# A change to a kernel

A Trainium2 kernel in raw Bass. Each change is traced through the code before it is run; then its result is given, and at the end why.

## The inputs

From the reference program:

~~~python
D_MODEL = 1024
BATCH = 1
SEQ = 1024
DEPTH = 2
DEC_BATCH = 8
DEC_SEQ = 1
PAST_LEN = 1024
PAGE_SIZE = 128
N_POOL_LAYERS = DEPTH // 2
N_ATTN_LAYERS = DEPTH - N_POOL_LAYERS
POOL_WINDOWS = (2, 4, 8, 16)
POOL_GROUP_W = D_MODEL // len(POOL_WINDOWS)
POOL_HIST = max(POOL_WINDOWS) - 1
D_FF = 2816
CONV_W = 3
ATTN_GROUPS = ((128, 1), (512, 4), (2048, 16))
N_GROUPS = len(ATTN_GROUPS)
HEADS_PER_GROUP = 8
HEAD_DIM = 64
ROT_DIM = HEAD_DIM // 4
ROPE_THETA = 500000.0
ATTN_BLOCK = 128
NORM_EPS = 1e-6
NEG_INF = -1e30
kernel_name = "yoco_pool_dilated_decoder_step"
_drawn_inputs = setup_inputs
def setup_inputs(seed: int = 0) -> dict:
    key = jax.random.key(seed)
    ks = jax.random.split(key, 22)
    f32 = jnp.float32
    def nrm(k, shape, s):
        return jax.random.normal(k, shape, f32) * s
    qkv_w = N_GROUPS * HEADS_PER_GROUP * HEAD_DIM
    out_w = HEADS_PER_GROUP * HEAD_DIM
    kv_shape = lambda win: (DEC_BATCH, min(win, PAST_LEN), 2, HEADS_PER_GROUP, HEAD_DIM)
    return {
        'x_prompt': nrm(ks[0], (BATCH, SEQ, D_MODEL), 1.0),
        'x_sample': nrm(ks[1], (DEC_BATCH, DEC_SEQ, D_MODEL), 1.0),
        'state_pool': nrm(ks[2], (N_POOL_LAYERS, DEC_BATCH, POOL_HIST, D_MODEL), 1.0),
        'state_conv': nrm(ks[3], (DEPTH, DEC_BATCH, CONV_W - 1, 2 * D_FF), 1.0),
        'cache_kv_w128': nrm(ks[4], kv_shape(ATTN_GROUPS[0][0]), 1.0),
        'cache_kv_w512': nrm(ks[5], kv_shape(ATTN_GROUPS[1][0]), 1.0),
        'cache_kv_w2048': nrm(ks[6], kv_shape(ATTN_GROUPS[2][0]), 1.0),
        'g_pool': 1.0 + nrm(ks[7], (N_POOL_LAYERS, D_MODEL), 0.05),
        'w_pool': nrm(ks[8], (N_POOL_LAYERS, len(POOL_WINDOWS), POOL_GROUP_W, POOL_GROUP_W), POOL_GROUP_W ** -0.5),
        'pool_scale': 1.0 + nrm(ks[9], (N_POOL_LAYERS, D_MODEL), 0.05),
        'g_ffn': 1.0 + nrm(ks[10], (DEPTH, D_MODEL), 0.05),
        'w_up': nrm(ks[11], (DEPTH, D_MODEL, 2 * D_FF), D_MODEL ** -0.5),
        'conv_w': nrm(ks[12], (DEPTH, CONV_W, 2 * D_FF), CONV_W ** -0.5),
        'conv_b': nrm(ks[13], (DEPTH, 2 * D_FF), 0.01),
        'w_down': nrm(ks[14], (DEPTH, D_FF, D_MODEL), D_FF ** -0.5),
        'g_kv': 1.0 + nrm(ks[15], (D_MODEL,), 0.05),
        'w_kv': nrm(ks[16], (D_MODEL, 2 * qkv_w), D_MODEL ** -0.5),
        'k_gain': 1.0 + nrm(ks[17], (HEAD_DIM,), 0.05),
        'g_attn': 1.0 + nrm(ks[18], (N_ATTN_LAYERS, D_MODEL), 0.05),
        'w_q': nrm(ks[19], (N_ATTN_LAYERS, D_MODEL, qkv_w), D_MODEL ** -0.5),
        'q_gain': 1.0 + nrm(ks[20], (N_ATTN_LAYERS, HEAD_DIM), 0.05),
        'w_o': nrm(ks[21], (N_ATTN_LAYERS, out_w, D_MODEL), out_w ** -0.5),
    }
def setup_inputs(seed=0):
    import zlib
    import numpy as np
    out = dict(_drawn_inputs(seed))
    spreads = {}
    factors = {'conv_b': 6.611, 'g_attn': 8.0, 'q_gain': 8.0}
    for name, (base, spread) in spreads.items():
        noise = np.random.default_rng([zlib.crc32(name.encode()), seed]).standard_normal(out[name].shape)
        drawn = base * np.exp(spread * noise) if base else spread * noise
        out[name] = jnp.asarray(drawn.astype(out[name].dtype))
    for name, factor in factors.items():
        out[name] = (out[name] * factor).astype(out[name].dtype)
    return out
~~~

## The kernel

This version passes the check below. Parts that the changes do not touch are left out, as marked.

~~~python
from contextlib import ExitStack
import numpy as np
import concourse.bass as bass
import concourse.mybir as mybir
P = 128
D = 1024
T = 1024
NS = 8
N = T + NS
NC = 3
NW = N // NC
HN = N // 2
HB = HN // 2
KH = D // P // 2
KC = D // P
F = 2816
NF = F // P
# ... lines 18 to 22 left out
NP = NF // 2
BW = 144
WINDOWS = (2, 4, 8, 16)
GROUPS = 3
HEADS = 8
HD = 64
QW = HEADS * HD
# ... lines 30 to 43 left out
def build(nc, a, o):
    with ExitStack() as ctx:
# ... lines 46 to 49 left out
        ps = ctx.enter_context(nc.psum_tensor("ps", [P, 8, 512], F32))
# ... lines 51 to 54 left out
        ua = sb("ua", [P, 2 + N], F32, rx)
# ... lines 56 to 58 left out
        w24 = sb("w24", [P, 2, 1024], F32R, rx)
        w12 = sb("w12", [P, 2, 1024], F32R, rx)
# ... lines 61 to 74 left out
        utail = sb("utail", [P, 4, CT, NP])
# ... lines 76 to 97 left out
        dl = sb("dl", [P, 4, N], F32R, r1)
# ... lines 99 to 152 left out
        dwh, dwl = (tuple(t[:, i, h, :] for t in (wda, wdb) for i in range(2)) + tuple(b[:, i, :] for i in range(4))
                    for h, b in ((0, bwh), (1, bwl)))
        dxh, dxl = (tuple(t[:, i, :] for t in (a_, b) for i in range(4)) for a_, b in ((gdh, bxh), (gdl, bxl)))
# ... lines 156 to 204 left out
        qb = sb("qb", [P, 2, GROUPS, QW], F32, r2b)
        kc = sb("kc", [P, 3, QW], F32, r2b)
        vc = sb("vc", [P, GROUPS, QW], F32, r2b)
        prod = sb("prod", [P, 1, QW], F32, r2b)
# ... lines 209 to 215 left out
        pT = sq_flat[:, 520:520 + 3 * NS * 32]
# ... lines 217 to 266 left out
        PRODUCTS = ("P1", "P6", "P7", "P4", "P5", "P3", "P2")
        NSTEPS = 7 * NP
        FRESH = (0, 4, 6)
# ... lines 270 to 298 left out
        f_r, f_ct_pe, f_ct, f_ut, f_silu_ng, f_tap, f_hi, f_lo = (sem("f_" + n) for n in ("r", "ct_pe", "ct", "ut", "silu_ng", "tap", "hi", "lo"))
        f_s0h, f_s0l, f_sum, f_pr, f_cp, f_cs, f_rp, f_rc = (sem("f_" + n) for n in (
            "s0h", "s0l", "sum", "pr", "cp", "cs", "rp", "rc"))
        f_sums, f_ra = sem("f_sums"), sem("f_ra")
        f_a, f_b, f_conv, f_prod, f_kept = (sem("f_" + n) for n in ("a", "b", "conv", "prod", "kept"))
        sums_in = sem("sums_in")
        f_wd_in = [sem(f"f_wd_in{i}") for i in range(4)]
        f_dh, f_dl = sem("f_dh"), sem("f_dl")
        f_dn, f_fin, f_xa = sem("f_dn"), sem("f_fin"), sem("f_xa")
# ... lines 308 to 334 left out
        sm_vin = [sem(f"sm_vin{i}") for i in range(3)]
        sm_z = sem("sm_z")
        sm_p, sm_r = sem("sm_p"), sem("sm_r")
# ... lines 338 to 341 left out
        sm_o = sem("sm_o")
# ... lines 343 to 364 left out
        def three(w_hi, w_lo, m_hi, m_lo):
            return [(w_hi, m_hi), (w_hi, m_lo), (w_lo, m_hi)]
# ... lines 367 to 711 left out
        def pe_pool(pe):
            def pw(t, at):
                return t[:, 1 + at // 1024, at % 1024:at % 1024 + P]
            def windows(c):
# ... lines 716 to 725 left out
                for t in range(8):
# ... lines 727 to 733 left out
                    if t == 3:
                        pe.matmul(ps[:, b + 1, 0:halo], tok, band[:, k, w, P:P + halo], start=True, stop=False,
                                  skip_group_check=True)
# ... lines 737 to 747 left out
            def mix(d):
# ... lines 749 to 757 left out
                for k in range(2):
                    at = (2 * g + k) * 256 + e * P
                    parts += three(pw(wh, at), pw(wl, at), dh[:, (2 * g + k) % 4, :], dl[:, (2 * g + k) % 4, :])
# ... lines 761 to 779 left out
        def paired(L, i):
            return i == 6 or (L == 1 and i in (3, 5))
        def steps_before(L, i):
            return sum(NP - 2 if paired(L, j) else NP - 1 for j in range(i))
        def step_done(S, n):
            i, p = n // NP, n % NP
            if p < NP - 2 or (p == NP - 2 and not paired(S.L, i)):
                return (f_dn, S.dn + steps_before(S.L, i) + p + 1)
            return (f_fin, S.fin + KH * (i + 1))
        def slot_of(n):
            return 4 + n if n < 4 else n % 4
# ... lines 791 to 793 left out
        def product_done(S, f, name):
            if name == "P1":
                return S.pr + 1 if isinstance(f, int) and f == 0 else S.pr + 8 if isinstance(f, int) and f == 1 else 7 * f + (S.pr - 1)
# ... lines 797 to 803 stand in the diff
        def weights(S, f, name):
            return 4 * f + (S.lo - 4 + {"A11": 1, "s31": 2, "s24": 3, "A12": 4}[name])
# ... lines 806 to 808 left out
        AH, AL = slice(0, 512), slice(512, 1024)
        def bank2(b):
            return ps[:, b:b + 2, 0:HB]
        def cols2(t):
            return t.rearrange("p (c n) -> p c n", c=2)
        def sp_down(sp, L, S, n):
            i, p = n // NP, n % NP
            name, slot = PRODUCTS[i], slot_of(n)
            w = a["w_down"][L]
            r0, r1_ = slice(p * P, (p + 1) * P), slice((NP + p) * P, (NP + p + 1) * P)
            wsrc = {"P1": w[r0, AH], "P4": w[r1_, AL], "P2": w[r1_, AH]}.get(name)
            if wsrc is None:
                wsrc = wsum[L, {"P5": 0, "P6": 1, "P7": 2, "P3": 3}[name], r0, :]
            if name in ("P1", "P3", "P2"):
                xsrc = half(gs[L, p if name == "P1" else NP + p], 0 if name == "P3" else 1)
            else:
                xsrc = tsum[L, {"P5": 0, "P6": 1, "P7": 2, "P4": 3}[name], p]
            if n >= 4:
                sp.wait_ge(f_dl, S.dl + 2 * n - 6)
# ... lines 828 to 830 left out
                sp.wait_ge(f_lo, weights(S, NF - 1, "A12"))
            if i in (1, 3):
# ... lines 833 to 841 stand in the diff
        def sp_ffn(sp, L, S, begin, done):
            def up(f, part):
# ... lines 844 to 855 left out
            def keep(f):
                sp.wait_ge(f_prod, f + (S.prod + 1))
                sp.dma_start(gs[L, bass.ds(f, 1)].rearrange("o p n -> p (o n)"), cb[:, :]).then_inc(f_kept, 16)
                sp.wait_ge(f_silu_ng, 2 * f + (S.silu + 2))
                sp.dma_start(gneg[L, bass.ds(f, 1)].rearrange("o p n -> p (o n)"), gn[:, :]).then_inc(f_kept, 16)
# ... lines 861 to 880 left out
            sp.wait_ge(f_pr, product_done(S, NF - 1, "P1"))
# ... lines 882 to 889 left out
            for n in range(9, NSTEPS):
# ... lines 891 to 893 left out
                if n == NSTEPS - 8:
                    sp_conv_tails(sp, L)
                if n == 11:
                    sp.wait_ge(f_kept, S.kept + 32 * NF)
# ... lines 898 to 903 left out
        def act_w0(act, S, part):
            out, src, ready = {"A11": (w0a[:, 0, :], stage[:, 0, AH], (f_up_in[0], S.up_in + 32)),
# ... lines 906 to 908 left out
            act.wait_ge(*ready)
            nc.scalar.activation(out, src, ACT.Copy).then_inc(f_s0h, 1)
        def dve_low_w(v, out, src, hi, ready, signal):
            v.wait_ge(*ready)
# ... lines 913 to 921 left out
        def dve_s31(v, out):
            first = stage[:, :, :].rearrange("p s n -> p (s n)").rearrange("p (a n) -> p a n", n=1536)[:, :, 0:512]
            nc.vector.tensor_tensor(out.rearrange("p (a n) -> p a n", a=2), first,
                                    stage[:, 0, AL].unsqueeze(1).to_broadcast([P, 2, 512]), ALU.add).then_inc(f_sum, 1)
# ... lines 926 to 931 left out
        def dve_blocks(v, L):
# ... lines 933 to 970 left out
            nc.vector.memset(ua[:, 0:2], 0.0).then_inc(f_r, 1)
# ... lines 972 to 986 left out
        def act_copy_e1(act, S, f):
            act.wait_ge(f_pr, product_done(S, f, "P1"))
            if not (isinstance(f, int) and f == 0):
                act.wait_ge(f_cp, copied(S, f - 1, "C21"))
            nc.scalar.activation(bank2(2), bank2(0), ACT.Copy).then_inc(f_cp, 1)
        def act_copy_u2(act, S, f):
            act.wait_ge(f_pr, product_done(S, f, "P6"))
            if not (isinstance(f, int) and f == 0):
                act.wait_ge(f_cs, 2 * f + S.cs)
            nc.scalar.activation(cols2(half(acc, 0)), bank2(2), ACT.Copy).then_inc(f_cp, 1)
        def act_copy_c11(act, S, f):
            act.wait_ge(f_pr, product_done(S, f, "P2"))
            nc.scalar.activation(cols2(ua[:, 2:2 + HN]), bank2(0), ACT.Copy).then_inc(f_cp, 1)
        def act_copy_u3(act, S, f):
            act.wait_ge(f_pr, product_done(S, f, "P7"))
            nc.scalar.activation(cols2(half(acc, 1)), bank2(2), ACT.Copy).then_inc(f_cp, 1)
        def act_copy_c21(act, S, f):
            act.wait_ge(f_pr, product_done(S, f, "P4"))
            if not (isinstance(f, int) and f == 0):
                act.wait_ge(f_conv, 8 * f + S.conv)
            nc.scalar.activation(cols2(ub[:, 2:2 + HN]), bank2(2), ACT.Copy, scale=-1.0).then_inc(f_cp, 1)
        def act_high_w(act, out, src, ready):
            act.wait_ge(*ready)
            nc.scalar.activation(out, src, ACT.Copy).then_inc(f_hi, 1)
        def act_blocks(act, S, Sx):
# ... lines 1012 to 1019 left out
            nc.scalar.activation(w0a[:, 0, :], stage[:, 1, AL], ACT.Copy).then_inc(f_s0h, 1)
# ... lines 1021 to 1026 left out
            act.wait_ge(f_pr, product_done(S, 0, "P2"))
# ... lines 1028 to 1046 left out
        def pe_product(pe, S, w_hi, w_lo, b, bank, first, pre=None):
            hi, lo = blocks[b]
            parts = []
            for k in range(KH):
                cols = slice(k * P, (k + 1) * P)
                parts += three(w_hi[:, cols], w_lo[:, cols], hi[:, k, :], lo[:, k, :])
            for i, (w, m) in enumerate(parts):
                if pre and i % 3 == 0:
                    pe.wait_ge(*low_done(S.L, b, i // 3))
                for c in range(2):
                    mm = pe.matmul(ps[:, bank + c, 0:HB], w, m[:, c * HB:(c + 1) * HB], start=(first and i == 0),
                                   stop=(i == len(parts) - 1), skip_group_check=True)
            mm.then_inc(f_pr, 1)
        def pe_ffn(pe, L, S, Sx, done):
# ... lines 1061 to 1064 left out
            pe_product(pe, S, w0a[:, 0, :], w0a[:, 1, :], "B11", 0, True, True)
# ... lines 1066 to 1068 left out
            for c in range(2):
                mm = pe.matmul(ps[:, 2 + c, 0:HB], ident[:, :], cwT[:, 0:HB], start=True, stop=True)
            mm.then_inc(f_rp, 1)
            first0("s31")
            pe_product(pe, S, w31[:, 0, AL], w31[:, 1, AL], "T1", 4, True, True)
# ... lines 1074 to 1076 left out
            pe.wait_ge(f_cp, copied(S, 0, "e1"))
            pe_product(pe, S, wa[:, 0, :], wa[:, 1, :], "T2", 2, False, True)
            first0("A12")
            pe_product(pe, S, w0x[:, 0, :], w0x[:, 1, :], "B21", 0, False, True)
# ... lines 1081 to 1090 left out
            pe.wait_ge(f_cp, copied(S, 0, "u2"))
            pe_product(pe, S, w31[:, 0, AH], w31[:, 1, AH], "T3", 2, False, True)
            first0("s4")
            pe.wait_ge(f_cs, S.cs + 1)
            pe_product(pe, S, w0x[:, 0, :], w0x[:, 1, :], "B22", 4, False, True)
# ... lines 1096 to 1101 left out
            pe.wait_ge(f_cp, copied(S, 0, "U3"))
            pe_product(pe, S, w0a[:, 0, :], w0a[:, 1, :], "T4", 2, False, True)
            def p1(f):
                pe.wait_ge(f_lo, weights(S, f, "A11"))
                pe.wait_ge(f_cp, copied(S, f - 1, "C11"))
                pe_product(pe, S, wa[:, 0, :], wa[:, 1, :], "B11", 0, True)
# ... lines 1108 to 1111 left out
            def body(f, last, tails):
                pe.wait_ge(f_lo, weights(S, f, "s31"))
                pe.wait_ge(f_cs, 2 * f + S.cs)
                pe_product(pe, S, w31[:, 0, AL], w31[:, 1, AL], "T1", 4, True)
                pe.wait_ge(f_lo, weights(S, f, "s24"))
                pe.wait_ge(f_cp, copied(S, f, "e1"))
                pe_product(pe, S, w24[:, 0, AH], w24[:, 1, AH], "T2", 2, False)
                pe.wait_ge(f_lo, weights(S, f, "A12"))
                pe_product(pe, S, w12[:, 0, AH], w12[:, 1, AH], "B21", 0, False)
# ... lines 1121 to 1147 stand in the diff
                if i:
                    pe.wait_ge(f_xa, S.xa + KH * (i - 1) + d + 1)
                    if L == 1 and i in (4, 6):
                        result_copied(pe, RESULT_AT[i - 1], d)
                elif d < 2:
                    pe.wait_ge(f_cp, copied(S, NF - 1, "C21" if d else "C11"))
                elif d == 2:
                    pe.wait_ge(f_cs, S.cs + 2 * NF)
                else:
                    pe.wait_ge(f_ct, S.ct + 4)
            def step(n):
                i, p = n // NP, n % NP
                ready(n)
                for d in range(KH):
                    if p == 0:
                        free(i, d)
                    mm = one(n, d, p == NP - 1)
                    if p == NP - 1:
                        mm.then_inc(f_fin, 1)
                if p < NP - 1:
                    mm.then_inc(f_dn, 1)
            def last_two(i):
                n = NP * i + NP - 2
                ready(n)
                ready(n + 1)
                for d in range(KH):
                    one(n, d, False)
                    one(n + 1, d, True).then_inc(f_fin, 1)
                    if L == 1 and d >= 2:
                        pe_result(pe, RESULT_AT[i], d - 2)
# ... lines 1178 to 1196 stand in the diff
        TAILS = {(NF - 2, 0): (0,), (NF - 2, 1): (2,), (NF, 0): (1, 3)}
        TAIL_ORDER = [q for some in TAILS.values() for q in some]
        def kept_by(q):
            return max(2 * (i % NF) + i // NF + 1 for i in range(NP * q, NP * q + NP))
        def tail_out(q):
            i = TAIL_ORDER.index(q)
            return ps[0:CT * NP, 6 + i % 2, 0:P]
        def pe_conv_tails(pe, S, some):
            for q in some:
                i = TAIL_ORDER.index(q)
                pe.wait_ge(f_ut, S.ut + kept_by(q))
                if i >= 2:
                    pe.wait_ge(f_ct, S.ct + i - 1)
                pe.transpose(tail_out(q), utail[:, q, :, :].rearrange("p c j -> p (c j)"), ident[:, :]).then_inc(f_ct_pe, 1)
# ... lines 1211 to 1238 left out
        def dve_c22(v, S, f):
            v.wait_ge(f_cp, copied(S, f, "U3"))
            if not (isinstance(f, int) and f == 0):
                v.wait_ge(f_ut, 2 * f + S.ut)
                v.wait_ge(f_conv, 8 * f + S.conv)
            nc.vector.scalar_tensor_tensor(out=cols2(ub[:, 2 + HN:2 + N]), in0=bank2(4), scalar=-1.0, in1=cols2(half(acc, 1)),
                                           op0=ALU.mult, op1=ALU.subtract).then_inc(f_cs, 1)
        def dve_c12(v, S, f):
            v.wait_ge(f_pr, product_done(S, f, "P3"))
            nc.vector.tensor_tensor(cols2(ua[:, 2 + HN:2 + N]), bank2(4), cols2(half(acc, 0)), ALU.add).then_inc(f_cs, 1)
        def dve_norm(v, S, u, h, f):
            v.wait_ge(f_cp, copied(S, f, "C21" if h else "C11"))
            v.wait_ge(f_cs, 2 * f + (S.cs + 2 - h))
# ... lines 1252 to 1263 stand in the diff
                                           op0=ALU.mult, op1=ALU.add).then_inc(f_conv, 1)
            if t == 0:
                v.wait_ge(f_conv, 8 * f + (S.conv + own + 1))
            past = convh[:, bass.ds(f + h * NF, 1), L * 2 * NS + t:(L + 1) * 2 * NS:2].rearrange("p o s -> p (o s)")
            nc.vector.scalar_tensor_tensor(out=c[:, T:N], in0=past, scalar=w, in1=c[:, T:N],
                                           op0=ALU.mult, op1=ALU.add).then_inc(f_conv, 1)
        def dve_prod(v, S, f):
            v.wait_ge(f_silu_ng, 2 * f + (S.silu + 1))
            v.wait_ge(f_conv, 8 * f + (S.conv + 8))
            nc.vector.tensor_tensor(cb[:, :], ca[:, :], cb[:, :], ALU.mult).then_inc(f_prod, 1)
        def dve_ffn(v, L, S):
            def body(f, last):
                dve_norm(v, S, ua, 0, f - 1)
                dve_low_w(v, w24[:, 1, :], sq[:, 1, 0:1024], w24[:, 0, :], (f_hi, weights(S, f, "s24")), f_lo)
                dve_norm(v, S, ub, 1, f - 1)
# ... lines 1279 to 1314 stand in the diff
                v.wait_ge(f_pr, product_done(S, NF - 1, "P6"))
            v.wait_ge(f_dh, S.dh + 2 * n + 1)
            nc.vector.tensor_tensor(dwl[slot], dwr[slot], dwh[slot].bitcast(F32), ALU.subtract).then_inc(f_dl, 1)
            v.wait_ge(f_dh, S.dh + 2 * n + 2)
            if i == 1:
                ins = nc.vector.scalar_tensor_tensor(out=dxl[slot], in0=dxr[slot], scalar=-1.0, in1=dxh[slot].bitcast(F32),
                                                     op0=ALU.mult, op1=ALU.subtract)
            else:
                ins = nc.vector.tensor_tensor(dxl[slot], dxr[slot], dxh[slot].bitcast(F32), ALU.subtract)
            ins.then_inc(f_dl, 1)
# ... lines 1325 to 1331 stand in the diff
            v.wait_ge(f_fin, S.fin + KH * i + d + 1)
            if i < 4:
# ... lines 1334 to 1345 left out
        def pool_sums(q, L, S):
# ... lines 1347 to 1354 left out
            for it in range(SUM_ROUNDS):
                if it < NF:
                    q.wait_ge(f_kept, S.kept + 32 * (it + 1))
                if it < NF - 2:
                    q.wait_ge(f_up_in[1], S.up_in + 32 * min(it + 4, NF))
                else:
                    q.wait_ge(f_dl, S.dl + 2 * (2, 12, 15, 18, 24, 30, 36)[it - NF + 2])
                if it or L:
                    q.wait_ge(sums_in, summed(L, it - 1))
                for lag in W_LAGS:
# ... lines 1365 to 1367 left out
                    if lag == 0:
                        copy(s1, a1[:, AL])
                        copy(s3, a1[:, AH])
                    elif lag == 1:
                        add(s1, a2[:, AL])
                        add(s3, a1[:, AL])
# ... lines 1374 to 1400 left out
        def act_split_quad(act, S, Sx, i, d):
            j = KH * QUADS[i] + d
            act.wait_ge(f_xa, S.xa + KH * i + d + 1)
            if j == 0:
                act.wait_ge(f_cs, S.cs + 2 * NF)
# ... lines 1406 to 1424 left out
                        g.wait_ge(split_acc, Sx.acc + added(j - 1))
                    nc.gpsimd.tensor_tensor(half(acc, h), half(acc, h), half(sq[:, d % 2, 0:N], h), ALU.add).then_inc(split_acc, 1)
# ... lines 1427 to 1433 stand in the diff
                        copy_result(act, r, 0)
# ... lines 1435 to 1440 left out
        def split_quads_at(e, S, n, split_quad):
            for i in (3, 4, 5):
                d = n - NP * (i + 1) - 3
# ... lines 1444 to 1450 stand in the diff
                        continue
# ... lines 1452 to 1459 left out
        def act_ffn(act, L, S):
            def tap(f, h, late):
                c, u = (cb, ub) if h else (ca, ua)
# ... lines 1463 to 1476 stand in the diff
                nc.scalar.activation(gn[:, :], half(cb, h), ACT.Copy, scale=-1.0).then_inc(f_silu_ng, 1)
            def body(f, last, tails, h=1):
                act_copy_c21(act, S, f - 1)
                act_copy_e1(act, S, f)
                act_high_w(act, w12[:, 0, :], stage[:, 1, :], (f_up_in[1], 32 * f + (S.up_in + 32)))
                tap(f - 1, 0, h)
                tap(f - 1, 1, h)
# ... lines 1484 to 1494 stand in the diff
                    act_high_w(act, w31[:, 0, :], sq[:, 0, 0:1024], (f_sum, sums_of(S, f + 1, "s31")))
                    negated(f - 1, h)
                    act.wait_ge(f_pr, product_done(S, f, "P3"))
                    act_high_w(act, w24[:, 0, :], sq[:, 1, 0:1024], (f_sum, sums_of(S, f + 1, "s4")))
# ... lines 1499 to 1506 stand in the diff
                body(f, False, ((), ()), 0)
            with act.Fori(NP + 1, NF - 2) as f:
                body(f, False, ((), ()))
            for f in range(NF - 2, NF):
# ... lines 1511 to 1520 stand in the diff
            return slice((KH * D1 + d) * P, (KH * D1 + d + 1) * P)
        def result_copies(r, d):
            out = []
            for c, parts in enumerate(RESULTS[r]):
# ... lines 1525 to 1530 left out
        def pe_result(pe, r, d):
            pe.wait_ge(f_xa, ffn[1].xa + KH * (3, 5, 6)[r] + d + 1)
            for c, parts in enumerate(RESULTS[r]):
                for D1, tiles in parts:
                    for k, t in enumerate(tiles):
# ... lines 1536 to 1551 left out
        STORES = sum(2 * (len(p) + (r != 1)) for r, p in enumerate(RESULTS))
        def store_result(e, r, d):
            for i in (d - 1, d):
                result_copied(e, r, i)
            for parts in RESULTS[r]:
                for D1, tiles in parts:
                    cols = slice((KH * D1 + d - 1) * P, (KH * D1 + d + 1) * P)
                    e.dma_start(o["y_prompt"][0][tiles[0] * P:(tiles[-1] + 1) * P, cols].rearrange("(i p) n -> p i n", p=P),
                                yst[:, tiles[0]:tiles[-1] + 1, cols]).then_inc(y_out, 16)
            if r != 1:
                D1 = 1 if r == 0 else 0
                cols = slice((KH * D1 + d - 1) * P, (KH * D1 + d + 1) * P)
                e.dma_start(o["y_sample"][:, 0, cols], yst[0:NS, 8, cols]).then_inc(y_out, 16)
# ... lines 1565 to 1572 left out
        def sp_project(sp):
# ... lines 1574 to 1579 left out
            def body(g, last):
                for u in range(3):
                    for t in range(9):
# ... lines 1583 to 1593 left out
                        if last and u != 1:
                            kept = o["kv_w2048_prompt"][0, rows] if t < 8 else o["kv_w2048_sample"][:, 0]
# ... lines 1596 to 1602 left out
            for m, n in ((1, NSTEPS - 1), (0, NSTEPS), (2, NSTEPS)):
                sp.wait_ge(f_dl, S.dl + 2 * n)
# ... lines 1605 to 1615 left out
        def first_pieces(e, act, some):
            S = ffn[0]
            e.wait_ge(f_kept, S.kept + 32 * NF)
            for m in some:
                pj_piece(e, 0, m, act)
        def pj_piece(e, g, m, act):
# ... lines 1622 to 1627 left out
            for i in range(2):
# ... lines 1629 to 1631 left out
                elif act and m >= 6:
                    U, last = (n - 12) // KC, (n - 12) % KC
                    e.wait_ge(*((pj_pe, 27 * g + 9 * (U + 1)) if last == KC - 1 else (pj_half, 21 * g + (7 * U + last + 1))))
# ... lines 1635 to 1679 left out
        def dve_project(v):
# ... lines 1681 to 1694 left out
            def body(g, last):
                for u in range(3):
                    for t in range(9):
# ... lines 1698 to 1706 left out
                        v.wait_ge(rows_out[b], 144 * g + 16 * (J + 1 + (min(J, 3) + max(J - 6, 0) if last else 0)))
# ... lines 1708 to 1808 left out
        STEPS = [(0, n, 0, n > 0) for n in range(8)] + [(1, n, r, n > 0) for r in range(4) for n in range(2)] + \
# ... lines 1810 to 1812 left out
        def tile_rows(src, s):
            g, n, r, _ = STEPS[s]
# ... lines 1815 to 1830 left out
        KEYS = (P, P, 64)
        CACHES = ("cache_kv_w128", "cache_kv_w512", "cache_kv_w2048")
        ST = 3 * NS
        H_SC, H_NEW, H_SM = 3, 28, 33
        WIN = (128, 512, T)
        KV_PARTS = [(g, r, min(P, N - r), name) for g, name in enumerate(("kv_w128", "kv_w512"))
# ... lines 1837 to 1847 left out
        def sp_attention(sp):
# ... lines 1849 to 1859 left out
            def load_sample(n):
                s, g = n // 3, n % 3
                if g == 0:
                    if s >= 2:
                        sp.wait_ge(sm_p, n - 3)
                    sp.dma_start(qb[:, s % 2, :, :], qs[:, T + s, :].partition_broadcast(P)).then_inc(sm_q[s % 2], 16)
                if n >= 3:
                    sp.wait_ge(sm_p, n - 2)
                sp.dma_start(kc[0:KEYS[g], n % 3, :], a[CACHES[g]][s, ::DIL[g], 0].rearrange(
# ... lines 1869 to 1879 left out
            for s in range(NSTEP + 3):
# ... lines 1881 to 1886 left out
                for n in (2 * s - 4, 2 * s - 3):
                    if 0 <= n < ST:
                        load_sample(n)
                if 4 <= s < 4 + len(KV_PARTS):
                    g, first, rows, name = KV_PARTS[s - 4]
                    dst = (o[name + "_prompt"][0] if first < T else o[name + "_sample"][:, 0]).rearrange("t c h e -> t c (h e)")
                    at = first - (T - WIN[g]) if first < T else 0
# ... lines 1894 to 1901 stand in the diff
                    for k in range(3):
                        load_wo(sp, k)
        def values_of(s, g):
# ... lines 1905 to 1920 stand in the diff
            for part, dst in tile_rows(os_[STEPS[s][0]], s):
                e.dma_start(dst, osb[part, s % 3, :]).then_inc(rows_out[s % 3], 16)
# ... lines 1923 to 1940 left out
        def pe_attention(pe):
# ... lines 1942 to 1953 left out
            def scores(i):
# ... lines 1955 to 1967 left out
                for pair in range(2):
                    for w, slot in enumerate(slots):
                        for odd in range(2):
                            part = slice(64 * odd, 64 * odd + 64)
                            hp = 2 * half + pair
                            at = pair * span(i) + w * P
                            mm = pe.matmul(ps[:, b + odd, at:at + P], qT[part, s % 2, hp * P:(hp + 1) * P],
                                           kT[part, slot, hp * P:(hp + 1) * P], start=False, stop=True,
                                           skip_group_check=True)
# ... lines 1977 to 1986 left out
            def outputs(i):
# ... lines 1988 to 1992 left out
                for j in range(4):
                    h = 4 * (i % 2) + j
                    tiles = [s - 1, s] if wide(i) else [s]
                    for w, tile in enumerate(tiles):
                        n = j * len(tiles) + w
                        v = kv_tile(tile)[:, QW + h // 2 * P:QW + (h // 2 + 1) * P]
# ... lines 1999 to 2014 stand in the diff
                if i // 2 + 1 < NSTEP:
                    (turn_k if i % 2 else turn_q)(i // 2 + 1)
# ... lines 2017 to 2020 left out
                if i == H_SM:
                    pe.wait_ge(at_pb, wides(NH - 1))
                    pe.wait_ge(sm_r, ST)
                    pe.wait_ge(sm_new, 9)
                    for g in range(GROUPS):
                        pe.transpose(ps[0:64, 5, g * P:g * P + KEYS[g]], sc[0:KEYS[g], g * 64:(g + 1) * 64],
                                     ident[0:KEYS[g], 0:KEYS[g]])
# ... lines 2028 to 2031 left out
                if i == H_SM + 2:
                    pe.wait_ge(sm_st, 3)
                    for g in range(GROUPS):
                        mm = pe.transpose(ps[0:KEYS[g], 5, g * 64:(g + 1) * 64], sall[:, g * P:g * P + KEYS[g]],
                                          ident[0:64, 0:64])
# ... lines 2037 to 2047 stand in the diff
                nc.vector.tensor_copy(kT[:, s % 3, :] if k else qT[:, s % 2, :], ps[:, 7, :]).then_inc(at_tc, 1)
# ... lines 2049 to 2064 left out
            for i in range(NH + 2):
# ... lines 2066 to 2073 left out
                if 0 <= i - H_SC < ST:
# ... lines 2075 to 2077 left out
                    nc.vector.tensor_reduce(sc[0:KEYS[g], g * 64 + s * 8:g * 64 + s * 8 + 8],
                                            prod[0:KEYS[g], 0, :].rearrange("p (h e) -> p h e", h=HEADS), AX.X,
                                            ALU.add).then_inc(sm_r, 1)
                if 0 <= i - H_NEW <= GROUPS:
                    dve_new_keys(v, i - H_NEW)
                if i == H_SM:
                    v.wait_ge(sm_pe, 1)
                    nc.vector.tensor_reduce(stat[:, 0:1], ps[0:64, 5, 0:SK], AX.X, ALU.max, negate=True).then_inc(sm_st, 1)
                if i == H_SM + 1:
# ... lines 2087 to 2094 left out
                                            ALU.mult).then_inc(sm_st, 1)
                if i == H_SM + 2:
# ... lines 2097 to 2109 stand in the diff
            if g < GROUPS:
                if g == 0:
# ... lines 2112 to 2125 left out
        def dve_sample_probs(v):
            v.wait_ge(sm_pe, 3)
            v.wait_ge(sm_z, 1)
            for part, g0, g1 in ((P, 0, 2), (64, 2, 3)):
                nc.vector.tensor_copy(pT[0:part, g0 * 256:g1 * 256].rearrange("p (s w) -> p s w", w=32)[:, :, 0:HEADS],
# ... lines 2131 to 2142 left out
        def act_attention(act):
            for i in range(NH + 2):
# ... lines 2145 to 2159 left out
                if i == H_SM:
# ... lines 2161 to 2163 left out
        def pool_attention(q):
            q.wait_ge(pj_r, 5 * 18 * GROUPS)
            q.wait_ge(pj_s, 1 + 7 * 18 * GROUPS)
            nc.gpsimd.memset(pT, 0.0).then_inc(sm_z, 1)
            for n in range(ST):
# ... lines 2169 to 2172 left out
                wait(q, sm_r, n)
# ... lines 2174 to 2194 left out
        def dve_merge(v):
# ... lines 2196 to 2248 left out
            for t in range(8):
# ... lines 2250 to 2252 left out
                if t == 0:
                    dve_diagonal(v, 1)
# ... lines 2255 to 2294 left out
        def act_merge(act):
# ... lines 2296 to 2311 left out
                nc.scalar.activation(oTh[:, :, T:N], ps[:, 5, 0:4 * NS].rearrange("p (c s) -> p c s", c=4),
                                     ACT.Copy).then_inc(sm_fh, 1)
# ... lines 2314 to 2320 stand in the diff
                exps(t)
# ... lines 2322 to 2335 left out
            for i, d in enumerate(XORDER[1]):
# ... lines 2337 to 2355 left out
        def pe_merge(pe):
            def wo_parts(d):
                parts = []
                for k in range(4):
                    parts += three(woh[:, k, d * P:(d + 1) * P], wol[:, k, d * P:(d + 1) * P], oTh[:, k, :], oTl[:, k, :])
                return parts
            def columns(d, chunks, bank0):
                parts = wo_parts(d)
                for i, (w, m) in enumerate(parts):
                    for n, c in enumerate(chunks):
# ... lines 2366 to 2368 left out
            def turn(t):
# ... lines 2370 to 2373 left out
                for c in range(4):
                    cols = slice(c * P, (c + 1) * P)
                    out = ps[:, turn_bank(t), cols]
                    pe.matmul(out, ot[:, t % 2, 0, cols], ident[:, :], start=True, stop=False)
                    mm = pe.matmul(out, om[:, t % 4, 1, cols], ident[:, :], start=False, stop=True)
# ... lines 2379 to 2381 left out
            for t in range(8):
# ... lines 2383 to 2387 left out
                if t == 1:
                    pe.wait_ge(sm_st, 14)
                    for c in range(4):
                        cols = slice(c * P, (c + 1) * P)
# ... lines 2392 to 2405 left out
        def _(sp):
# ... lines 2407 to 2425 left out
        def _(g):
# ... lines 2427 to 2434 left out
        def _(act):
# ... lines 2436 to 2452 left out
        def _(pe):
# ... lines 2454 to 2463 left out
        def _(v):
# ... lines 2465 to 2540 left out
~~~

## The check

Each version is built for the chip and then run in the instruction-level simulator with its race detector on. The run must end, and the outputs must be finite and agree with the reference within bounds. A version can fail by a data race, a semaphore race, a deadlock, NaN or inf, wrong values, a read of memory that it has not written, or a refusal by the build. The simulator fills memory that was never written with NaN and refuses most reads of bytes that still belong to an earlier tile.

## Change 1, to the kernel above

~~~diff
--- before.py
+++ after.py
@@ -797,7 +797,7 @@
             if isinstance(f, int) and f == 0:
                 return S.pr + {"P5": 2, "P6": 3, "P2": 4, "P7": 5, "P3": 6, "P4": 7}[name]
             if isinstance(f, int) and f == NF - 1 and name in ("P3", "P4"):
-                return S.pr + 7 * f + {"P3": 6, "P4": 7}[name]
+                return S.pr + 7 * f + {"P4": 6, "P3": 7}[name]
             return 7 * f + (S.pr + {"P5": 2, "P6": 3, "P2": 4, "P7": 5, "P3": 7, "P4": 8}[name])
         def copied(S, f, name):
             return 5 * f + (S.cp + {"e1": 1, "u2": 2, "C11": 3, "U3": 4, "C21": 5}[name])
@@ -833,9 +833,9 @@
                 sp.wait_ge(sums_in, summed(L, max(NP + p + 1, W_ROUND[p] + 3) if i == 1 else NP + p + 5))
             sp.dma_start(dwr[slot], wsrc).then_inc(f_wd_in[n % 4], 16)
             if n == 5:
-                sp.wait_ge(f_b, S.ab + NF)
+                sp.wait_ge(f_a, S.ab + NF)
             if n == 7:
-                sp.wait_ge(f_pr, product_done(S, NF - 1, "P4"))
+                sp.wait_ge(f_pr, product_done(S, NF - 1, "P3"))
             if i == 0:
                 sp.wait_ge(f_kept, S.kept + 32 * (p + 1))
             sp.dma_start(dxr[slot], xsrc).then_inc(f_wd_in[n % 4], 16)
@@ -1121,27 +1121,37 @@
                 pe_conv_tails(pe, S, tails[0])
                 pe.wait_ge(f_cp, copied(S, f, "u2"))
                 pe_product(pe, S, w31[:, 0, AH], w31[:, 1, AH], "T3", 2, False)
-                if not last:
+                if last:
+                    pe.wait_ge(f_dl, S.dl + 2)
+                    pe.wait_ge(f_cp, copied(S, f, "C11"))
+                    pe_down_part(pe, 0, 0, False)
+                    pe.wait_ge(f_cp, copied(S, f, "U3"))
+                    pe_product(pe, S, w12[:, 0, AL], w12[:, 1, AL], "T4", 2, False)
+                    pe.wait_ge(f_cs, 2 * f + (S.cs + 1))
+                    pe_product(pe, S, w24[:, 0, AL], w24[:, 1, AL], "B22", 4, False)
+                else:
                     p1(f + 1)
-                pe.wait_ge(f_cs, 2 * f + (S.cs + 1))
-                pe_product(pe, S, w24[:, 0, AL], w24[:, 1, AL], "B22", 4, False)
-                pe_conv_tails(pe, S, tails[1])
-                pe.wait_ge(f_cp, copied(S, f, "U3"))
-                pe_product(pe, S, w12[:, 0, AL], w12[:, 1, AL], "T4", 2, False)
+                    pe.wait_ge(f_cs, 2 * f + (S.cs + 1))
+                    pe_product(pe, S, w24[:, 0, AL], w24[:, 1, AL], "B22", 4, False)
+                    pe_conv_tails(pe, S, tails[1])
+                    pe.wait_ge(f_cp, copied(S, f, "U3"))
+                    pe_product(pe, S, w12[:, 0, AL], w12[:, 1, AL], "T4", 2, False)
             body(1, False, ((), ()))
             with pe.Fori(2, NF - 2) as f:
                 body(f, False, ((), ()))
             for f in range(NF - 2, NF):
                 body(f, f == NF - 1, [TAILS.get((f, h), ()) for h in range(2)])
+        def pe_down_part(pe, n, d, last):
+            i, p, slot = n // NP, n % NP, slot_of(n)
+            cols = slice(d * P, (d + 1) * P)
+            for j, (w, m) in enumerate(three(dwh[slot][:, cols], dwl[slot][:, cols], dxh[slot], dxl[slot])):
+                for c in range(2):
+                    mm = pe.matmul(ps[:, 2 * d + c, 0:HB], w, m[:, c * HB:(c + 1) * HB],
+                                   start=(i in FRESH and p == 0 and j == 0), stop=(last and j == 2), skip_group_check=True)
+            return mm
         def pe_down(pe, L, S):
             def one(n, d, last):
-                i, p, slot = n // NP, n % NP, slot_of(n)
-                cols = slice(d * P, (d + 1) * P)
-                for j, (w, m) in enumerate(three(dwh[slot][:, cols], dwl[slot][:, cols], dxh[slot], dxl[slot])):
-                    for c in range(2):
-                        mm = pe.matmul(ps[:, 2 * d + c, 0:HB], w, m[:, c * HB:(c + 1) * HB],
-                                       start=(i in FRESH and p == 0 and j == 0), stop=(last and j == 2), skip_group_check=True)
-                return mm
+                return pe_down_part(pe, n, d, last)
             def ready(n):
                 pe.wait_ge(f_dl, S.dl + 2 * n + 2)
             def free(i, d):
@@ -1178,19 +1188,21 @@
                 if L == 1:
                     for d in range(2, KH):
                         pe_result(pe, RESULT_AT[i], d)
-            ready(0)
-            for d in range(3):
+            for d in range(1, 3):
                 free(0, d)
                 one(0, d, False)
             ready(1)
             for d in range(3):
                 one(1, d, False)
             pe_conv_tails(pe, S, TAILS[NF, 0])
+            ready(2)
+            for d in range(3):
+                one(2, d, False)
             free(0, 3)
-            one(0, 3, False).then_inc(f_dn, 1)
-            one(1, 3, False).then_inc(f_dn, 1)
+            for n in range(3):
+                one(n, 3, False).then_inc(f_dn, 1)
             for i in range(7):
-                for p in range(2 if i == 0 else 0, NP - 2 if paired(L, i) else NP):
+                for p in range(3 if i == 0 else 0, NP - 2 if paired(L, i) else NP):
                     step(NP * i + p)
                 if paired(L, i):
                     last_two(i)
@@ -1252,12 +1264,12 @@
             if isinstance(f, int) and f == 0:
                 v.wait_ge(f_rc, S.rc + 3)
             nc.vector.tensor_tensor(u[:, 2:2 + N], u[:, 2:2 + N], rb[:, :], ALU.mult).then_inc(f_b if h else f_a, 1)
-        def dve_tap(v, L, S, f, h, t):
+        def dve_tap(v, L, S, f, h, t, gate_first=False):
             c, u = (cb, ub) if h else (ca, ua)
-            own = 2 * h if t == 1 else 1 + 2 * h
+            own = 1 + (4 * (1 - h) if gate_first else 2 * h)
             w = cwT[:, bass.ds(f + ((L * 3 + t) * 2 * NF + h * NF), 1)]
             if t == 1:
-                v.wait_ge(f_tap, 2 * f + (S.tap + 1 + h))
+                v.wait_ge(f_tap, 2 * f + (S.tap + (2 - h if gate_first else 1 + h)))
             else:
                 v.wait_ge(f_conv, 8 * f + (S.conv + own))
             nc.vector.scalar_tensor_tensor(out=c[:, 0:T], in0=u[:, t:t + T], scalar=w, in1=c[:, 0:T],
@@ -1279,36 +1291,40 @@
                 dve_low_w(v, w12[:, 1, :], stage[:, 1, :], w12[:, 0, :], (f_hi, weights(S, f, "A12")), f_lo)
                 dve_tap(v, L, S, f - 1, 0, 1)
                 dve_tap(v, L, S, f - 1, 1, 1)
+                if last:
+                    dve_down(v, S, 0)
                 dve_tap(v, L, S, f - 1, 0, 0)
                 if not last:
                     dve_low_w(v, wa[:, 1, :], stage[:, 0, AH], wa[:, 0, :], (f_hi, weights(S, f + 1, "A11")), f_lo)
                 dve_tap(v, L, S, f - 1, 1, 0)
                 if not last:
                     dve_w_s31(v, S, f + 1)
-                else:
-                    dve_down(v, S, 0)
                 dve_c22(v, S, f)
                 dve_prod(v, S, f - 1)
                 if not last:
                     dve_w_low31(v, S, f + 1)
                     dve_w_s24(v, S, f + 1)
+                    dve_c12(v, S, f)
                 else:
                     dve_down(v, S, 1)
-                dve_c12(v, S, f)
             body(1, False)
             with v.Fori(2, NF - 1) as f:
                 body(f, False)
             body(NF - 1, True)
             f = NF - 1
-            dve_norm(v, S, ua, 0, f)
             dve_norm(v, S, ub, 1, f)
             dve_down(v, S, 2)
-            dve_tap(v, L, S, f, 0, 1)
-            dve_tap(v, L, S, f, 1, 1)
+            dve_c12(v, S, f)
+            dve_norm(v, S, ua, 0, f)
+            dve_tap(v, L, S, f, 1, 1, True)
             dve_down(v, S, 3)
-            dve_tap(v, L, S, f, 0, 0)
-            dve_tap(v, L, S, f, 1, 0)
+            dve_tap(v, L, S, f, 1, 0, True)
+            dve_tap(v, L, S, f, 0, 1, True)
+            dve_down(v, S, 4)
+            dve_tap(v, L, S, f, 0, 0, True)
+            dve_down(v, S, 5)
             dve_prod(v, S, f)
+            dve_down(v, S, 6)
         def dve_down(v, S, n):
             i, slot = n // NP, slot_of(n)
             if n < 4:
@@ -1325,7 +1341,7 @@
         def act_down(act, S, n):
             i, slot = n // NP, slot_of(n)
             act.wait_ge(f_wd_in[n % 4], S.wd_in[n % 4] + 32 * (n // 4) + 32)
-            act.wait_ge(*((f_pr, product_done(S, NF - 1, "P5" if n < 4 else "P4")) if n < 8 else step_done(S, n - 4)))
+            act.wait_ge(*((f_pr, product_done(S, NF - 1, "P5" if n < 4 else "P3")) if n < 8 else step_done(S, n - 4)))
             nc.scalar.activation(dwh[slot], dwr[slot], ACT.Copy).then_inc(f_dh, 1)
             nc.scalar.activation(dxh[slot], dxr[slot], ACT.Copy, scale=-1.0 if i == 1 else 1.0).then_inc(f_dh, 1)
         def add_x(v, S, i, d):
@@ -1427,7 +1443,7 @@
         def adds_after(S, i):
             return NP * (i + 1) + (1 if paired(S.L, i) else 2)
         def act_downs(act, S):
-            for n in range(4, NSTEPS):
+            for n in range(7, NSTEPS):
                 act_down(act, S, n)
                 for i, r in RESULT_AT.items():
                     if S.L == 1 and n == adds_after(S, i):
@@ -1444,7 +1460,7 @@
                 if 0 <= d < KH:
                     split_quad(e, S, split[1], i, d)
         def dve_downs(v, S):
-            for n in range(4, NSTEPS):
+            for n in range(7, NSTEPS):
                 dve_down(v, S, n)
                 for i in range(6):
                     if n != adds_after(S, i):
@@ -1463,14 +1479,15 @@
                 act.wait_ge(f_b if h else f_a, f + (S.ab + 1))
                 if not (isinstance(f, int) and f == 0):
                     act.wait_ge(f_prod, f + S.prod)
-                    act.wait_ge(f_kept, 32 * f + S.kept)
+                    if h:
+                        act.wait_ge(f_kept, 32 * f + S.kept)
                 nc.scalar.activation(c[:, :], u[:, 2:2 + N], ACT.Identity,
                                      bias=cbT[:, bass.ds(f + (L * 2 * NF + h * NF), 1)],
                                      scale=cwT[:, bass.ds(f + ((L * 3 + 2) * 2 * NF + h * NF), 1)]).then_inc(f_tap, 1)
                 nc.scalar.activation(utail[:, 2 * h + late, :, bass.ds(f - NP * late, 1)].rearrange("p c o -> p (c o)"),
                                      u[:, T:2 + N], ACT.Copy).then_inc(f_ut, 1)
-            def silu(f):
-                act.wait_ge(f_conv, 8 * f + (S.conv + 6))
+            def silu(f, taps=6):
+                act.wait_ge(f_conv, 8 * f + (S.conv + taps))
                 nc.scalar.activation(ca[:, :], ca[:, :], ACT.Silu).then_inc(f_silu_ng, 1)
             def negated(f, h):
                 act.wait_ge(f_prod, f + (S.prod + 1))
@@ -1484,11 +1501,11 @@
                 act_copy_u2(act, S, f)
                 if not last:
                     act_high_w(act, wa[:, 0, :], stage[:, 0, AH], (f_up_in[0], 32 * f + (S.up_in + 64)))
+                else:
+                    act_down(act, S, 0)
                 act.wait_ge(f_conv, 8 * f + (S.conv - 2))
                 act_copy_c11(act, S, f)
                 silu(f - 1)
-                if last:
-                    act_down(act, S, 0)
                 act_conv_tails(act, L, S, tails[0])
                 act_copy_u3(act, S, f)
                 if not last:
@@ -1499,8 +1516,6 @@
                 else:
                     act_down(act, S, 1)
                     negated(f - 1, 1)
-                    act_down(act, S, 2)
-                    act_down(act, S, 3)
                 act_conv_tails(act, L, S, tails[1])
             body(1, False, ((), ()), 0)
             with act.Fori(2, NP + 1) as f:
@@ -1511,10 +1526,15 @@
                 body(f, f == NF - 1, [TAILS.get((f, h), ()) for h in range(2)])
             f = NF - 1
             act_copy_c21(act, S, f)
+            act_down(act, S, 2)
+            tap(f, 1, 1)
+            act_down(act, S, 3)
             tap(f, 0, 1)
-            tap(f, 1, 1)
             act_conv_tails(act, L, S, TAILS[NF, 0])
-            silu(f)
+            act_down(act, S, 4)
+            silu(f, 8)
+            act_down(act, S, 5)
+            act_down(act, S, 6)
             negated(f, 1)
         RESULTS = ([[(1, (5, 6, 7))]], [[(1, (0, 1, 2, 3))], [(0, (0, 1, 2, 3))]], [[(0, (4, 5, 6, 7))], [(1, (4,))]])
         def result_cols(D1, d):
@@ -1894,8 +1914,9 @@
                     sp.dma_start(dst[at:at + rows], kvs[g, first:first + rows]).then_inc(out_w, 16)
                 if s == 17:
                     sp.wait_ge(sm_p, ST)
+                    sp.wait_ge(sm_r, ST)
                     sp.dma_start(diag, a["diag"]).then_inc(in_diag, 16)
-                for n in {11: [4], 12: [5], 13: [6], 14: [7], 17: [0], 18: [1], 19: [2], 20: [3]}.get(s, []):
+                for n in {11: [4], 12: [5], 13: [6], 14: [7], 17: [0, 1], 18: [2, 3]}.get(s, []):
                     load_v(sp, n)
                 if s == NSTEP:
                     sp.wait_ge(sm_st, 12)
@@ -1905,16 +1926,15 @@
             if s >= 4:
                 j = GROUPS * (s - 4) + g
                 return vlate0[:, j, :] if j < 8 else vlate1[:, j - 8, :]
-            return vc[:, g, :] if s % 3 == 0 else qb[:, s % 3 - 1, g, :]
+            if s == 3:
+                return (kc[:, 1, :], kc[:, 2, :], prod[:, 0, :])[g]
+            return vc[:, g, :] if s == 0 else qb[:, s - 1, g, :]
         def load_v(e, s):
-            if s == 3:
-                e.wait_ge(sm_o, 3)
             for g in range(GROUPS):
                 e.dma_start(values_of(s, g)[0:KEYS[g], :], a[CACHES[g]][s, ::DIL[g], 1].rearrange(
                     "t h e -> t (h e)")).then_inc(sm_vin[s % 3], 16)
-        def value_step(i):
-            n = i - H_SM - 3
-            return {0: 0, 1: 1, 2: 2, 3: 3}.get(n), 0 if n == 4 else None
+        VALUES_AT = {40: (0, 0), 41: (0, 1), 42: (0, 2), 44: (1, 0), 45: (1, 1), 46: (1, 2)}
+        DIAGONAL_AT = 43
         def store_o(e, s):
             e.wait_ge(at_oc, 2 * s + 2)
             e.wait_ge(at_e, 2 * s + 2)
@@ -1999,16 +2019,19 @@
                         mm = pe.matmul(ps[:, 6, j * P:(j + 1) * P], probT[:, i % 2, n * P:(n + 1) * P], v,
                                        start=(w == 0), stop=(w == len(tiles) - 1))
                 mm.then_inc(at_o, 1)
-            def values(s):
-                pe.wait_ge(sm_vin[s % 3], 48 * (2 if s == 0 else 3 if s % 3 < 2 else 2))
-                if s == 0:
+            def values(four, g):
+                if four == 0 and g == 0:
+                    for i in range(3):
+                        pe.wait_ge(sm_vin[i], 48 * (3, 3, 2)[i])
                     pe.wait_ge(sm_st, 7)
-                if s == 4:
+                if four == 1 and g == 0:
                     pe.wait_ge(sm_st, 13)
-                for g in range(GROUPS):
-                    pe.matmul(ps[32 * (s % 4):32 * (s % 4) + 32, 5, :],
-                              pT[0:KEYS[g], (g * NS + s) * 32:(g * NS + s + 1) * 32], values_of(s, g)[0:KEYS[g], :],
-                              start=(g == 0), stop=(g == GROUPS - 1), tile_position=(0, 32 * (s % 4))).then_inc(sm_o, 1)
+                for j in range(4):
+                    s = 4 * four + j
+                    mm = pe.matmul(ps[32 * j:32 * j + 32, 5, :],
+                                   pT[0:KEYS[g], (g * NS + s) * 32:(g * NS + s + 1) * 32], values_of(s, g)[0:KEYS[g], :],
+                                   start=(g == 0), stop=(g == GROUPS - 1), tile_position=(0, 32 * j), skip_group_check=True)
+                mm.then_inc(sm_o, 1)
             for i in range(NH + 2):
                 if i < NH:
                     scores(i)
@@ -2037,11 +2060,8 @@
                     mm.then_inc(sm_pe, 1)
                     pe.wait_ge(sm_st, 4)
                     pe.matmul(ps[0:NS, 5, 448:472], sel8, an, start=True, stop=True).then_inc(sm_pe, 1)
-                sample, _ = value_step(i)
-                if sample is not None:
-                    values(sample)
-            for sample in range(4, NS):
-                values(sample)
+                if i in VALUES_AT:
+                    values(*VALUES_AT[i])
         def dve_attention(v):
             def turned(s, k):
                 v.wait_ge(at_tp, 2 * s + 1 + k)
@@ -2097,13 +2117,12 @@
                     dve_sample_probs(v)
                 if 0 <= i - H_SM - 3 < GROUPS:
                     dve_new_values(v, i - H_SM - 3)
-                _, four = value_step(i)
-                if four is not None:
+                if i == DIAGONAL_AT:
                     v.wait_ge(in_diag, 16)
                     v.wait_ge(sm_st, 12)
-                    dve_diagonal(v, four)
+                    dve_diagonal(v, 0)
         def dve_diagonal(v, four):
-            v.wait_ge(sm_o, 12 * (four + 1))
+            v.wait_ge(sm_o, GROUPS * (four + 1))
             nc.vector.tensor_tensor((om1, om2)[four], ps[:, 5, :], diag, ALU.mult).then_inc(sm_st, 1)
         def dve_new_keys(v, g):
             tmp = om1[0:NS, :]
@@ -2314,7 +2333,7 @@
             def split_wo(k):
                 act.wait_ge(piece_in[k % 3], 64 * GROUPS + 16 * (k // 3 + 1))
                 nc.scalar.activation(woh[:, k, :], stage[:, k % 3, :], ACT.Copy).then_inc(wo_h, 1)
-            act.wait_ge(sm_o, 12)
+            act.wait_ge(sm_o, GROUPS)
             for k in range(3):
                 split_wo(k)
             for t in range(8):
~~~

### Trace

1. The hunks in order.
 - `product_done`: for f=NF-1, P4 becomes 6 and P3 becomes 7.
 - `sp_down`: at n=5 the wait moves from `f_b` to `f_a`; at n=7 from P4 to P3.
 - `pe_ffn` body: the last trip runs down part (0,0) in banks 0-1, then T4 in banks 2-3, then B22 in banks 4-5.
 - `pe_down_part` is lifted out of `pe_down`; the prologue now takes n=0..2.
 - `dve_tap` gains `gate_first`; `dve_ffn` moves c12, the norms, the taps and downs 0..6.
 - `act_down` waits P3 for n=4..7; the later down loops start at 7.
 - Act `tap` keeps the `f_kept` wait for h=1 only; `silu` gets `taps`; the last act sequence runs tap(f,1) before tap(f,0).
 - Attention: sample values are regrouped by four and by g, with s=3 values in `kc` and `prod`; `sm_o` counts 3 per four; the diagonal and `load_v` timing change.

2. Product numbering. PE in the last trip issues P5, P6, P2, P7, then T4 (P4), then B22 (P3). With P1(NF-1) at 7f+pr-1+..., P7 is count 5, so T4 is 6 and B22 is 7. The new table says `{"P4": 6, "P3": 7}`. The last product is now P3, and the waits that meant "all products done" (`sp_down` n=7, `act_down` n=4..7) name P3. Consistent.

3. Does down part (0,0) overwrite banks 0-1 too early? It follows `f_cp` at `copied(S, f, "C11")`, after `act_copy_c11` has read bank 0, and P2 was the last product there. Its operands follow `f_dl` at dl+2, which `dve_down(v, S, 0)` raises. Act issues `act_down(act, S, 0)` after `act_copy_u2` and before C11, so PE's wait needs P5, P6 and the n=0 loads. DVE takes down 0 after its two t=1 taps, whose `f_tap` act raised earlier. No cycle on the printed lines. `step` now starts at p=3 for i=0, and the prologue raises `f_dn` three times, which agrees with the old count.

4. Conv counts with `gate_first`. DVE runs (h,t) = (1,1), (1,0), (0,1), (0,0), each raising `f_conv` twice: 1-2, 3-4, 5-6, 7-8. For h=1, own = 1: t=0 waits 1, then 2, the two writes of (1,1). For h=0, own = 5: waits 5, then 6, the two writes of (0,1). `f_tap` is awaited at +1 for h=1 and +2 for h=0, matching act's swapped order. `silu(f, 8)` waits for all eight, needed because (0,0) is now last. Correct.

5. The dropped `f_kept` for h=0. The h=0 tap writes `ca`; `keep` sends `cb` and `gn`. `ca` is last read by `dve_prod`, and `f_prod` is still awaited. `negated` writes `gn` after the h=1 tap, which still awaits `f_kept`. Closed.

6. `f_a` at n=5: norm of `ua` is now the later norm (`dve_norm(v, S, ua, 0, f)` after c12), so f_a = ab+NF covers both on the DVE queue. Where SP places `keep(NF-1)` against loads 4..6 lies in left-out lines; no verdict is drawn from it.

7. The act swap touches one more semaphore. Each tap ends with
 `nc.scalar.activation(utail[:, 2 * h + late, ...` and `.then_inc(f_ut, 1)`.
 Who counts on the order of the two halves? `pe_conv_tails` waits `f_ut` at S.ut + `kept_by(q)`, with
 `max(2 * (i % NF) + i // NF + 1 for i in range(NP * q, NP * q + NP))`.
 With NF=22 and NP=11: q=0 (i 0..10) gives 21; q=2 (i 22..32) gives 2*10+2 = 22; q=1 (i 11..21) gives 2*21+1 = 43; q=3 (i 33..43) gives 2*21+2 = 44.
 Those numbers assume h=0 before h=1 within every f. For f=0..20 the body still runs tap(f-1, 0) then tap(f-1, 1), so q=0 and q=2 hold.

8. The last f=21. Act now runs `tap(f, 1, 1)`, `act_down(act, S, 3)`, `tap(f, 0, 1)`. After 42 increments, the 43rd comes with utail index 2*1+1 = 3, column 10; the 44th comes with index 1, column 10. PE's final tails are `TAILS[NF, 0]` = (1, 3). For q=1 PE waits `f_ut` >= ut+43 and transposes `utail[:, 1, :, :]`, all 11 columns. That wait is met by the write of utail 3, one tap too early. `kept_by` and `TAILS` stand unaltered after the diff.

9. Does another wait order the utail 1 write before that transpose? PE before `pe_conv_tails(pe, S, TAILS[NF, 0])` has: C21 copied, `f_cs` = cs+2*NF (c12), `ready(1)` = dl+4 (down 1). q=1 is index 2 in `TAIL_ORDER` [0, 2, 1, 3], so it also waits `f_ct` >= ct+1, from an earlier tail. `ready(2)` comes after the tails. None follows tap(f,0): that tap waits `f_a`, raised by the `ua` norm after c12, and act must first finish down 3. So PE can read column 10 of q=1 while, or before, ScalarE writes it. The Trainium skill's overview says engines run in parallel and synchronize only through semaphores; no semaphore joins these two accesses. It fails already in L=0, on its first pass.

10. The likely schedule: c12 is raised early, tap(f,1) follows the earlier norm of `ub`, then act performs two copies for down 3 while PE is released. In L=0 that column was not yet written at all on the printed lines, so the read could also yield NaN; the unordered pair itself is what the detector sees.

11. Attention in brief. Values (four, g): `sm_o` rises by one per call, and `GROUPS * (four + 1)` is 3 and 6, matching `VALUES_AT` 40..42 and 44..46 around the diagonal at 43. `sm_vin` 48*(3, 3, 2) counts s=0,3,6 / 1,4,7 / 2,5: right. `prod` and `kc` for s=3 load after `sm_p` and `sm_r` at ST, so their last readers are done. The four column strips start at 0, 32, 64, 96, separate quadrants, so `start` clears only its own strip. Closed.

12. Weighing: product order, conv counts and the attention regrouping hold. The one fault is `kept_by(1)` = 43, met by the wrong half after the swap: PE's transpose of utail 1 and act's write to it are unordered on every schedule. NaN is a possible companion but comes behind it. The forecast is a data race on `utail`.

Verdict before the run: it fails with a data race (chance of passing: 4 in 100).

### Result

The version failed with a data race.

~~~text
RaceCondition: Single-core race (core 0)
WRITE(utail) without proper synchronization with prior op READ(utail) which is PE instruction #4171, but this WRITE is only synchronized with PE instructions through #4140.
Prior Instruction I-7078 :  PE Matmult wait:S[f_ct]>=1 out=[dt.float32@ps_set+3072:[[4096, 110], [1, 128]]] in=[dt.float32@ident_set:[[128, 128], [1, 128]], dt.float32@utail_set+110:[[440, 128], [1, 110]]] start_tensor_calc=True stop_tensor_calc=True is_transpose=True tile_size=(128, 128) tile_position=(0, 0)  update:S[f_ct_pe]++1
Current Instruction I-3251 : ACT Activation out=[dt.float32@utail_set+120:[[440, 128], [11, 10]]] in=[dt.float32@ua_set+1024:[[1034, 128], [1, 10]], 0, 1, 0] func=ActivationFunctionType.Copy  update:S[f_ut]++1
~~~

## Trying a fix

Steps 7 to 9 found it. PE's read at `utail+110` is q=1; ACT's write at `utail+120`, from `ua`, is its column 10, increment 44. `kept_by(1)` must give 44, `kept_by(3)` 43. Correcting the count keeps the swapped taps; printed `f_conv` and `f_tap` counts already follow it.

~~~diff
--- before.py
+++ after.py
@@ -1210,5 +1210,5 @@
         TAIL_ORDER = [q for some in TAILS.values() for q in some]
         def kept_by(q):
-            return max(2 * (i % NF) + i // NF + 1 for i in range(NP * q, NP * q + NP))
+            return max(2 * (i % NF) + (i // NF ^ (i % NF == NF - 1)) + 1 for i in range(NP * q, NP * q + NP))
         def tail_out(q):
             i = TAIL_ORDER.index(q)
~~~

`kept_by` becomes 21, 44, 22, 43 for q=0..3, so the transpose of q=1 follows ACT's last `utail` write. The longer PE wait closes no printed cycle: `tap(f, 0, 1)` needs C21, downs 2 and 3 and the `ua` norm after `c12`, all of whose PE products precede the wait. The remaining risk is a hidden fault, chiefly where left-out SP lines place `keep(NF-1)` relative to loads 4 and 5, which DVE now needs before its last product. Chance of passing: 77 in 100.

The patched version passed the check.

The run confirms that the new thresholds remove the reported pair, and that the placement of `keep(NF-1)`, left open by the forecast, causes no failure; the patched version was not run on a chip. The patch cures the fault, and it is the 44 for q=1 that does so: `kept_by(3)` did not have to become 43, since its old 44 also comes after the 43rd increment. It gives up only the overlap of q=1's transpose with the last tap; q=3, queued behind it, waits for 44 as well. Swapping q=1 and q=3 was not tried.

## Why change 1 failed

Rule, from the code: a count on `f_ut` that stops between two swapped increments names a write only under the increment order that the count was made for.

In the kernel before the change the same `kept_by` was safe because h=0 came before h=1 in every trip, the last included. A chip is exposed to the same fault, since the Trainium skill's overview says engines synchronize only through semaphores; the transposed column could be stale (not run).

The trace in hindsight. The verdict before the run was right, and steps 7 to 9 decided it. Step 6 found that the `f_a` wait covers both norms and left undecided only where SP places `keep(NF-1)` against loads 4..6, which lies in left-out lines; the patched version, which leaves those SP lines alone, passed. Step 10's NaN was offered as a possibility and the message does not report one. The products, conv counts and attention regrouping of steps 2, 4 and 11 stand in the patched version, which passed the check.

To carry over. When a change swaps two producers that raise one shared semaphore, recount every wait threshold on it and check which write the awaited increment now stands for, including in helper functions the diff leaves alone.
